# A change to a kernel

A Trainium2 kernel in Tile. Each change is traced through the code before it is run; then its result is given, and at the end why.

## The inputs

From the reference program:

~~~python
D_MODEL = 1024
BATCH = 1
SEQ = 256
DEPTH = 1
N_MIXERS = 2
MLSTM_HEADS = 4
MLSTM_DK = 128
MLSTM_DV = D_MODEL // MLSTM_HEADS
MLSTM_CHUNK = 128
QK_WIDTH = MLSTM_HEADS * MLSTM_DK
V_WIDTH = MLSTM_HEADS * MLSTM_DV
N_GATE_COLS = 4 * MLSTM_HEADS
MLSTM_IN_WIDTH = 2 * QK_WIDTH + 2 * V_WIDTH + N_GATE_COLS
FORGET_BIAS = 3.0
POOL_WINDOWS = (2, 4, 8, 16)
POOL_GROUPS = len(POOL_WINDOWS)
POOL_GROUP_WIDTH = D_MODEL // POOL_GROUPS
D_FF = 4 * D_MODEL
PLE_DIM = 256
N_MLSTM_LAYERS = (DEPTH + N_MIXERS - 1) // N_MIXERS
N_POOL_LAYERS = DEPTH // N_MIXERS
EPS = 1e-6
CHUNK = 64
Q_BLOCK = 128
FOX_HEADS = 8
FOX_HEAD_DIM = 64
FOX_WIDTH = FOX_HEADS * FOX_HEAD_DIM
RWKV_HEADS = 8
RWKV_HEAD_DIM = 64
RWKV_WIDTH = RWKV_HEADS * RWKV_HEAD_DIM
W_LORA = 64
A_LORA = 64
G_LORA = 128
GN_EPS = 64e-5
PEER_HEADS = 8
PEER_N_KEYS = 128
PEER_N_EXPERTS = PEER_N_KEYS * PEER_N_KEYS
PEER_HALF = 128
PEER_TOPK = 16
PEER_TOKEN_BLOCK = 128
DN_ALPHA = (2 * DEPTH) ** 0.25
LN_EPS = 1e-5
def setup_inputs(seed=0):
    out = dict(first_inputs(seed))
    for name, value in second_inputs(seed + 1).items():
        if name != "x":
            out[name + "_2"] = value
    return out
def setup_inputs(seed=0):
    import zlib
    import numpy as np
    out = dict(_drawn_inputs(seed))
    spreads = {}
    factors = {'norm_ple': 5.877,
     'ple_gate_b': 26.945,
     'fox_f_bias_2': 38.144,
     'rwkv_w2_2': 8.0,
     'rwkv_k_k_2': 37.732,
     'rwkv_k_a_2': 3.901,
     'rwkv_ln_g_2': 4.872,
     'rwkv_ln_b_2': 33.527,
     'ln1_b_2': 3.963,
     'ln2_b_2': 5.682}
    for name, (base, spread) in spreads.items():
        noise = np.random.default_rng([zlib.crc32(name.encode()), seed]).standard_normal(out[name].shape)
        drawn = base * np.exp(spread * noise) if base else spread * noise
        out[name] = __import__('jax').numpy.asarray(drawn.astype(out[name].dtype))
    for name, factor in factors.items():
        out[name] = (out[name] * factor).astype(out[name].dtype)
    return out
~~~

## The kernel

This version passes the check below. Parts that the changes do not touch are left out, as marked.

~~~python
import math
from contextlib import ExitStack
from itertools import chain
import concourse.bass as bass
import concourse.tile as tile
from concourse import mybir
from concourse._compat import with_exitstack
F = mybir.dt.float32
R = mybir.dt.float32r
BF = mybir.dt.bfloat16
I32 = mybir.dt.int32
U32 = mybir.dt.uint32
AF = mybir.ActivationFunctionType
OP = mybir.AluOpType
PSUM = bass.MemoryType.PSUM
S, D = 256, 1024
BIG = 1e30
MAN = {mybir.EngineType.DVE}
@with_exitstack
def block_kernel(ctx: ExitStack, tc: tile.TileContext, I, out):
    nc = tc.nc
    V, A, T, G = nc.vector, nc.scalar, nc.tensor, nc.gpsimd
    fixed = ctx.enter_context(tc.tile_pool(name="fixed", bufs=1))
    xap = ctx.enter_context(tc.tile_pool(name="xap", bufs=1))
    wst, xts = ExitStack(), ExitStack()
    const = ctx.enter_context(tc.tile_pool(name="const", bufs=1, side="right"))
    sm = ctx.enter_context(tc.tile_pool(name="sm", bufs=3, side="right"))
    wraw = ctx.enter_context(tc.tile_pool(name="wraw", bufs=4, side="right"))
    WF = 1056
    rings = [(wst.enter_context(tc.tile_pool(name="wsp", bufs=3, side="right")), WF)]
    turn = [0]
    xtp = xts.enter_context(tc.tile_pool(name="xtp", bufs=1, side="right"))
    psA = ctx.enter_context(tc.tile_pool(name="psA", bufs=4, space=PSUM))
    psB = ctx.enter_context(tc.tile_pool(name="psB", bufs=4, space=PSUM))
    rcx = ExitStack()
    rc = rcx.enter_context(tc.tile_pool(name="rwkv_c", bufs=1))
    b1 = ExitStack()
    res = b1.enter_context(tc.tile_pool(name="res", bufs=2))
    jkp = b1.enter_context(tc.tile_pool(name="jkp", bufs=1))
    def pa():
        return psA.tile([128, 512], F, tag="a", name="pa")
    def pb():
        return psB.tile([128, 512], F, tag="b", name="pb")
    def row_major(ap):
        return ap.rearrange("(t p) d -> p t d", p=128)
    mix_row = jkp.tile([8, 128], F, name="mix_row")
    nc.sync.dma_start(out=mix_row, in_=I["norm_mix"][0].rearrange("(k p) -> k p", p=128))
    x0 = res.tile([128, 2, D], F, tag="h", name="x0")
    def x_load(c):
        nc.sync.dma_start(out=x0[:, :, c * 512:(c + 1) * 512], in_=row_major(I["x"][0][:, c * 512:(c + 1) * 512]))
    x_load(0)
    jp = const.tile([128, 128], I32, name="jp")
    G.iota(jp, pattern=[[1, 128]], base=0, channel_multiplier=-1)
    def cmp_const(nm, src, val, op, pool=const):
        t = pool.tile([128, 128], F, name=nm)
        V.tensor_scalar(t, src, float(val), None, op0=op)
        return t
    ident = fixed.tile([128, 128], F, name="ident")
    G.tensor_scalar(ident, jp, 0.0, None, op0=OP.is_equal)
    vec_rows = {}
    vecs_raw = jkp.tile([128, 128], F, name="vecs_raw")
# ... lines 62 to 72 left out
    def bcast(src1d, n):
        return bass.AP(tensor=src1d.tensor, offset=src1d.offset, ap=[[0, 128], [1, n]])
    def row_const(nm, src1d, n, pool=const, **kw):
        t = pool.tile([128, n], F, name=nm, **kw)
        G.dma_start(out=t, in_=bcast(src1d, n))
        return t
# ... lines 79 to 82 left out
    def warm(n):
        ps = pb()
        for _ in range(n):
            T.matmul(ps[:, :128], lhsT=ident, rhs=ident, start=True, stop=True)
    warm(4)
    mix_col = const.tile([128, 8], F, name="mix_col")
    V.tensor_copy(mix_col, mix_ps[:, :8])
    vecs = const.tile([128, 128], F, name="vecs")
    def vec(nm, k):
        if nm == "norm_mix":
            return mix_col[:, k:k + 1]
        c = vec_rows[nm] + k
        return vecs[:, c:c + 1]
    bg_bc = row_const("bg_bc", I["mlstm_b_gates"][0].rearrange("a b -> (a b)"), 16)
    pgb_bc = row_const("pgb_bc", I["ple_gate_b"][0], D, res, tag="row")
    def rsqrt(v, n):
        for y in rsqrt_steps(v, n):
            pass
        return y
    def rsqrt_steps(v, n):
        t = sm.tile([128, n], I32, tag=f"rq0_{n}", name="rq0")
        V.tensor_scalar(t, v.bitcast(I32), 1, None, op0=OP.logical_shift_right)
        yi = sm.tile([128, n], I32, tag=f"rq1_{n}", name="rq1")
        V.tensor_scalar(yi, t, -1.0, float(0x5F3759DF), op0=OP.mult, op1=OP.add)
        y = yi.bitcast(F)
        hv = sm.tile([128, n], F, tag=f"rq2_{n}", name="rq2")
        V.tensor_scalar(hv, v, -0.5, None, op0=OP.mult)
        for it in range(3):
            a = sm.tile([128, n], F, tag=f"rq3_{n}", name="rq3")
# ... lines 112 to 117 left out
            y2 = sm.tile([128, n], F, tag=f"rq4_{n}", name="rq4")
# ... lines 119 to 121 left out
    def rms_stats(h, eps=1e-6, n=D):
        ss = sm.tile([128, 2], F, tag="ss", name="ss")
        for t in range(2):
            junk = jkp.tile([128, D], BF, tag="junk", name="junk")
            A.activation(out=junk, in_=h[:, t], func=AF.Square, accum_out=ss[:, t:t + 1])
        v = sm.tile([128, 2], F, tag="ssv", name="ssv")
        V.tensor_scalar(v, ss, 1.0 / n, eps, op0=OP.mult, op1=OP.add)
        return rsqrt(v, 2)
    def to_T(h, tbs, gain, tag="xt", nk=8, pool=xtp, cs=None, lazy=False, bank=pb):
        x1 = pool.tile([128, nk, S], R, tag=tag + "1", name=tag + "1")
        x2 = pool.tile([128, nk, S], R, tag=tag + "2", name=tag + "2")
# ... lines 133 to 162 left out
    def wload(W, k0, kn, pieces, eng=None, tags=("w1", "w2")):
        cn = sum(n for _, n in pieces)
        raw = wraw.tile([128, WF], F, tag="raw", name="raw")
        ring, width = rings[turn[0] % len(rings)]
        turn[0] += 1
        w1, w2 = (ring.tile([128, width], R, tag=w, name="w") for w in tags)
# ... lines 169 to 177 left out
    def mm3(o, a, b, start, stop):
        (a1, a2), (b1, b2) = a, b
        T.matmul(o, lhsT=a1, rhs=b1, start=start, stop=False)
        T.matmul(o, lhsT=a1, rhs=b2, start=False, stop=False)
        T.matmul(o, lhsT=a2, rhs=b1, start=False, stop=stop)
# ... lines 183 to 207 left out
    def tok_gemm(W, c0, xt, nk=8, bank=pa, **kw):
        ps = [bank(), bank()]
        gemm(W, ((c0, 512),), xt, [(ps[t], t, t, 0, 512) for t in range(2)], nk, **kw)
        return ps
    def split_gemm(xt, load, between):
        ps, ws = [pa(), pa()], []
        for t in range(2):
            for m in range(4):
                if t == 0:
                    ws.append(load(m))
                for i in range(2):
                    k = 2 * m + i
                    ts = slice(t * 128, (t + 1) * 128)
                    mm3(ps[t], (xt[0][:, k, ts], xt[1][:, k, ts]), (ws[m][0][:, i], ws[m][1][:, i]), k == 0, k == 7)
            between(t, ps[t])
    def feat_gemm(W, pieces, xt, bank=None):
        nb = sum(n for _, n in pieces) // 128
        ps = [(bank or pa)() for _ in range((nb + 1) // 2)]
        gemm(W, pieces, xt, [(ps[n // 2][:, (n % 2) * S:(n % 2 + 1) * S], n // 2, None, n * 128, S)
                             for n in range(nb)])
        return ps
    def row_bc(col2, nm):
        ps = pb()
        for t in range(2):
            T.matmul(ps[:, t * 128:(t + 1) * 128], lhsT=col2[:, t:t + 1].to_broadcast([128, 128]),
                     rhs=ident, start=True, stop=True)
        o = jkp.tile([128, S], F, tag="rowbc", name=nm, bufs=2)
        V.tensor_copy(o, ps[:, :S])
        return o
    def logsig(src, n, m):
        ab = sm.tile([128, n, m], F, tag="ls0", name="ls0", bufs=1)
        V.scalar_tensor_tensor(ab, src, -1.0, src, op0=OP.mult, op1=OP.max)
        e = sm.tile([128, n, m], F, tag="ls1", name="ls1", bufs=1)
        A.activation(out=e, in_=ab, func=AF.Exp, scale=-1.0)
        l = sm.tile([128, n, m], F, tag="ls2", name="ls2", bufs=1)
        A.activation(out=l, in_=e, func=AF.Ln, bias=1.0)
        o = sm.tile([128, n, m], F, tag="ls3", name="ls3", bufs=1)
        V.scalar_tensor_tensor(o, src, 0.0, l, op0=OP.min, op1=OP.subtract)
        return o
    w_in = I["mlstm_w_in"][0]
    H = 4
    mx = ExitStack()
    mp = mx.enter_context(tc.tile_pool(name="mlstm", bufs=1))
    mw = mx.enter_context(tc.tile_pool(name="mlstm_w", bufs=2))
# ... lines 252 to 255 left out
    def first_pair(k0):
        if k0 == 2:
            x_load(1)
        pair(k0)
# ... lines 260 to 267 left out
    gT = mp.tile([16, S], F, name="gT")
# ... lines 269 to 272 left out
    js = jkp.tile([128, 128], I32, name="js")
# ... lines 274 to 277 left out
    ones = const.tile([128, 128], F, name="ones")
    V.memset(ones, 1.0)
    gt = mp.tile([128, 2, 16], F, name="gt")
# ... lines 281 to 283 left out
    so = mp.tile([128, 2, D], F, name="so")
    for t in range(2):
        A.activation(out=so[:, t, 512:1024], in_=ops[t], func=AF.Sigmoid, scale=rstd[:, t:t + 1])
    qT = mp.tile([128, H, S], F, name="qT")
    kT = mp.tile([128, H, S], F, name="kT")
# ... lines 289 to 304 left out
    bt = mp.tile([128, 2, 8], F, name="bt")
    V.tensor_copy(bt, bps[:, :16].rearrange("p (t c) -> p t c", t=2))
    gp = mp.tile([128, 2, 2, 8], F, name="gp")
# ... lines 308 to 316 left out
    cm = [mp.tile([8, 128 + S], F, name=f"cm{i}") for i in range(2)]
# ... lines 318 to 330 left out
    mt = mp.tile([128, 2, 8], F, name="mt")
# ... lines 332 to 335 left out
    em = mp.tile([128, 2, 8], F, name="em")
# ... lines 337 to 339 left out
    mask_f = mp.tile([128, 2, 128], F, name="mask_f")
    mask_b = mp.tile([128, 2, 128], F, name="mask_b")
# ... lines 342 to 346 left out
    for h in range(H):
# ... lines 348 to 351 left out
        for d in range(2):
# ... lines 353 to 357 left out
            e = mw.tile([128, 384], F, tag="e", name="e")
# ... lines 359 to 367 left out
            p = mp.tile([128, 384], F, name=f"pt{h}_{d}")
# ... lines 369 to 371 left out
    def pblk(h, d, s, t):
        if d == 0:
            o = t * 128 if s == 0 else 256
        else:
            o = 0 if s == 0 else 128 + t * 128
        return pt[h, d][:, o:o + 128]
    def pairs(d, t):
        return [s for s in range(2) if (s <= t if d == 0 else s >= t)]
    vt = mp.tile([128, 2, H, 257], F, name="vt")
# ... lines 381 to 386 left out
    hh = mp.tile([128, 2, D], F, name="hh")
    hs = mp.tile([128, 8], F, name="hs")
    hv = mp.tile([128, 8], F, name="hv")
    def heads(t, h0):
        for h in (h0, h0 + 1):
            nps = [pa(), pb()]
            rd = sm.tile([128, 2], F, tag="rd", name="rd")
# ... lines 394 to 405 left out
            junk = jkp.tile([128, D], BF, tag="junk", name="junk")
            c = h // 2 * 4 + t * 2 + h % 2
            A.activation(out=junk[:, :256], in_=o, func=AF.Square, accum_out=hs[:, c:c + 1])
    def head_scale(g):
        q = slice(g * 4, g * 4 + 4)
        V.tensor_scalar(hv[:, q], hs[:, q], 1.0 / 256, 1e-6, op0=OP.mult, op1=OP.add)
        return rsqrt(hv[:, q], 4)
    def gated(g, hr):
        for t in range(2):
            for i in range(2):
                hc = slice((2 * g + i) * 256, (2 * g + i + 1) * 256)
                V.scalar_tensor_tensor(hh[:, t, hc], hh[:, t, hc], hr[:, t * 2 + i:t * 2 + i + 1], so[:, t, hc],
                                       op0=OP.mult, op1=OP.mult)
# ... lines 419 to 432 left out
    h1 = res.tile([128, 2, D], F, tag="h", name="h1")
# ... lines 434 to 444 left out
    r2 = sm.tile([128, 2], F, tag="r2", name="r2", bufs=1)
    V.tensor_tensor(r2, rstd, rstd, op=OP.mult)
    with tc.tile_pool(name="mlp", bufs=2) as lp:
        acc = [[pa() for c in range(2)] for t in range(2)]
        def hidden(n0):
            p4 = feat_gemm(I["mlp_w1"][0], ((n0 * 128, 512),), xt, pb)
            s1 = lp.tile([128, 4, S], R, tag="s1", name="s1")
            s2 = lp.tile([128, 4, S], R, tag="s2", name="s2")
            for q in range(2):
                rl = lp.tile([128, 512], F, tag="rl", name="rl")
                A.activation(out=rl, in_=p4[q], func=AF.Relu)
                sq = lp.tile([128, 512], F, tag="sq", name="sq")
# ... lines 457 to 463 left out
        mask4 = rc.tile([128, 2, 2, 128], BF, name="mask4")
# ... lines 465 to 467 left out
        pidx = lp.tile([128, 128], I32, name="pidx", bufs=1)
        G.iota(pidx, pattern=[[0, 128]], base=0, channel_multiplier=1)
        jidx = lp.tile([128, 128], I32, name="jidx", bufs=1)
        G.iota(jidx, pattern=[[1, 128]], base=0, channel_multiplier=0)
        lvl = rc.tile([128, 7, 128], BF, name="lvl")
        for b in range(7):
            xi = lp.tile([128, 128], I32, name="xi", bufs=1)
            xj = lp.tile([128, 128], I32, name="xj", bufs=1)
            V.tensor_scalar(xi, pidx, b, None, op0=OP.logical_shift_right)
            V.tensor_scalar(xj, jidx, b, None, op0=OP.logical_shift_right)
            xf = lp.tile([128, 128], F, name="xf", bufs=1)
            V.tensor_tensor(xf, xi, xj, op=OP.subtract)
            V.tensor_scalar(xj, xj, 1, None, op0=OP.bitwise_and)
            xg = lp.tile([128, 128], F, name="xg", bufs=1)
            V.tensor_scalar(xg, xj, 0.0, None, op0=OP.is_equal)
            if b == 0:
                l0 = lp.tile([128, 128], F, name="l0", bufs=1)
# ... lines 485 to 490 left out
        hsel = rc.tile([128, 2], F, name="hsel")
# ... lines 492 to 494 left out
        dec = rc.tile([128, 129], F, name="dec")
        di = lp.tile([128, 129], I32, name="di", bufs=1)
        G.iota(di, pattern=[[1, 129]], base=0, channel_multiplier=-1)
        EH = math.exp(-0.5)
        V.tensor_scalar(dec, di, 0.0, -EH, op0=OP.is_gt, op1=OP.mult)
        dmid = rc.tile([128, 1], F, name="dmid")
        V.tensor_copy(dmid, dec[:, 64:65])
        V.tensor_scalar(dec, dec, dmid, None, op0=OP.subtract)
# ... lines 503 to 514 left out
        h2 = res.tile([128, 2, D], F, tag="h", name="h2")
# ... lines 516 to 519 left out
    ALPHA = 2.0 ** 0.25
    nf_bc = row_const("nf_bc", I["norm_final"], D, res, tag="row")
    xa = xap.tile([128, 2, D], F, name="xa")
    plx = ExitStack()
    lp = plx.enter_context(tc.tile_pool(name="ple", bufs=1))
    pr = lp.tile([128, 2, 256], F, name="pr")
    nc.sync.dma_start(out=pr, in_=row_major(I["p"][0, 0]))
    p1, p2 = to_T(pr, (0, 1), None, tag="pt", nk=2, pool=lp)
    pw = lp.tile([128, 2, D], F, name="pw")
# ... lines 529 to 535 left out
    fv = fvx.enter_context(tc.tile_pool(name="fox_v", bufs=1, side="right"))
    vF = fv.tile([128, 2, 512], F, name="vF")
    rings[:] = rings * 3 + [(wszx.enter_context(tc.tile_pool(name="wsz", bufs=2, side="right")), D)] * 2
    turn[0] = 0
    h3 = res.tile([128, 2, D], F, tag="h", name="h3")
    Wg = I["ple_gate_w"][0]
    nfs = lp.tile([128, D], F, name="nfs")
    A.activation(out=nfs, in_=nf_bc, func=AF.Copy, scale=ALPHA * math.sqrt(D))
    ss = sm.tile([128, 2, 2], F, tag="ss4", name="ss4")
    def gated(t, c, ps):
        cs = slice(c * 512, (c + 1) * 512)
        z = lp.tile([128, 512], F, tag="z", name="z", bufs=2)
        V.scalar_tensor_tensor(z, ps, rstd[:, t:t + 1], pgb_bc[:, cs], op0=OP.mult, op1=OP.add)
        yield
        A.activation(out=z, in_=z, func=AF.Sigmoid)
        V.tensor_tensor(z, z, pw[:, t, cs], op=OP.mult)
        yield
        V.tensor_tensor(h3[:, t, cs], h2[:, t, cs], z, op=OP.add)
        junk = jkp.tile([128, D], BF, tag="junk", name="junk")
        A.activation(out=junk[:, :512], in_=h3[:, t, cs], func=AF.Square, accum_out=ss[:, t, c:c + 1])
        yield
    def normed(t, ps):
        yield from gated(t, 1, ps)
        v = sm.tile([128, 1], F, tag="lnv", name="lnv")
        V.scalar_tensor_tensor(v, ss[:, t, 0:1], D * 1e-6, ss[:, t, 1:2], op0=OP.add, op1=OP.add)
        rs = rsqrt(v, 1)
        yield
        for c in range(2):
            cs = slice(c * 512, (c + 1) * 512)
            V.scalar_tensor_tensor(xa[:, t, cs], h3[:, t, cs], rs, nfs[:, cs], op0=OP.mult, op1=OP.mult)
            yield
# ... lines 567 to 572 left out
    def norm_next(t, n=1):
        for _ in range(n):
            next(norms[t], None)
    def chained(t, ps):
        norms.append(normed(t, ps))
        if t == 0:
            values_w.append(wload(I["w_in_2"][0], 0, 2, ((1024, 512),)))
            norm_next(0, 5)
        else:
            norm_next(1)
            norm_next(0)
# ... lines 584 to 590 left out
    def values_load(m):
        if m:
            values_w.append(wload(W2, 2 * m, 2, ((1024, 512),), G if m < 3 else V))
        return values_w[m]
    def values(t, ps):
        A.activation(out=vF[:, t], in_=ps, func=AF.Copy)
        if t == 0:
            norm_next(1, 9)
            for k0 in range(0, 8, 2):
                pair(k0, (1,))
# ... lines 601 to 607 left out
    m2 = mid.enter_context(tc.tile_pool(name="mid", bufs=1))
    yf1 = m2.tile([128, 4, S], R, name="yf1")
    yf2 = m2.tile([128, 4, S], R, name="yf2")
    yr = [[m2.tile([128, 4, 128], R, name=f"yr{t}{i}") for i in range(2)] for t in range(2)]
    sgp = mid.enter_context(tc.tile_pool(name="sgp", bufs=1))
    mixp = ExitStack()
    rp = mixp.enter_context(tc.tile_pool(name="rwkv", bufs=1))
    rwx = ExitStack()
    rw = rwx.enter_context(tc.tile_pool(name="rwkv_f", bufs=1))
    RB = 1544
    lo_raw = rw.tile([128, 512], F, name="lo_raw")
    A.dma_start(out=lo_raw[0:64], in_=I["rwkv_w2_2"][0])
    A.dma_start(out=lo_raw[64:128], in_=I["rwkv_a2_2"][0])
    g2 = rp.tile([128, 512], F, name="g2")
    A.dma_start(out=g2, in_=I["rwkv_g2_2"][0])
    w0_bc = rw.tile([128, 512], F, tag="vT", name="w0_bc")
    A.dma_start(out=w0_bc, in_=bcast(I["rwkv_w0_2"][0], 512))
    lng = rp.tile([128, 512], F, name="lng")
    A.dma_start(out=lng, in_=bcast(I["rwkv_ln_g_2"][0], 512))
    lnb = rp.tile([128, 512], F, name="lnb")
    A.dma_start(out=lnb, in_=bcast(I["rwkv_ln_b_2"][0], 512))
    omu = rp.tile([128, 14], F, name="omu")
    m0 = vec_rows["rwkv_mu_2"]
    V.tensor_scalar(omu, vecs[:, m0:m0 + 14], -1.0, 1.0, op0=OP.mult, op1=OP.add)
    fT = fv.tile([8, S], F, name="fT")
    fb = fv.tile([8, 1], F, name="fb")
# ... lines 634 to 650 left out
    lor = rw.tile([128, 2, S], F, name="lor")
    shifted(lor, 1536)
    kT_ = rp.tile([128, 4, S], F, name="kT_")
    shifted(kT_, 512)
    tw = rw.tile([64, S], F, name="tw")
    A.activation(out=tw, in_=lor[0:64, 0], func=AF.Tanh)
    sgl = rp.tile([128, S], F, name="sgl")
    A.activation(out=sgl, in_=lor[:, 1], func=AF.Sigmoid)
    sw = rw.tile([128, 2, 512], F, name="sw")
# ... lines 660 to 664 left out
    aT = rw.tile([128, 4, S], F, name="aT")
# ... lines 666 to 669 left out
    kn = rp.tile([128, 4, S], F, name="kn")
# ... lines 671 to 677 left out
    n2 = sm.tile([128, 16], F, tag="n2", name="n2", bufs=1)
    V.tensor_scalar(n2, ps[:, :16], 1e-24, None, op0=OP.max)
    rn = rw.tile([128, 2, 4, 128], F, tag="rT", name="rn")
# ... lines 681 to 691 left out
    rT = rw.tile([128, 4, S], F, name="rT")
    shifted(rT, 0)
    vT = rw.tile([128, 4, S], F, name="vT")
    shifted(vT, 1024)
    c2 = lambda a: a.rearrange("p (c t) -> p c t", c=2)
    AR = rp.tile([128, 4, 2, 2, 128], F, name="AR")
    sx = rp.tile([128, 4], F, name="sx")
    vtok = rp.tile([128, 2, 512], F, name="vtok")
    bktok = rp.tile([128, 2, 512], F, name="bktok")
    bps = pb()
    for f in range(4):
# ... lines 703 to 707 left out
        Pe = rw.tile([128, 2, 129], F, tag="Pe", name="Pe", bufs=2)
        Pi = rw.tile([128, 2, 129], F, tag="Pi", name="Pi", bufs=2)
# ... lines 710 to 714 left out
        V.tensor_tensor(b_, b_, a_, op=OP.mult)
        V.tensor_tensor(c2(b_), c2(b_), Pi[:, :, 1:129], op=OP.mult)
        V.tensor_scalar(a_, a_, -1.0, vec("rwkv_k_a_2", f), op0=OP.add, op1=OP.mult)
        V.scalar_tensor_tensor(a_, a_, 1.0, k_, op0=OP.add, op1=OP.mult)
# ... lines 719 to 731 left out
    bon = rp.tile([128, 2, 8], F, name="bon")
    V.tensor_copy(bon, bps[:, :16].rearrange("p (t h) -> p t h", t=2))
    foxp = ExitStack()
    fp = foxp.enter_context(tc.tile_pool(name="fox", bufs=1))
    fw = foxp.enter_context(tc.tile_pool(name="fox_w", bufs=2))
    qF = fp.tile([128, 4, S], F, name="qF")
    kF = fp.tile([128, 4, S], F, name="kF")
# ... lines 739 to 744 left out
    fl = fp.tile([128, 2, 8], F, name="fl")
# ... lines 746 to 751 left out
    cn = fp.tile([8, S], F, name="cn")
    cb = fp.tile([72, S], BF, name="cb")
# ... lines 754 to 757 left out
    for i in (1, 2):
        cq = fp.tile([8, S], BF, name=f"cq{i}")
# ... lines 760 to 763 left out
    sel = fp.tile([72, 8], BF, name="sel")
# ... lines 765 to 767 left out
    idb = fp.tile([128, 128], BF, name="idb")
    V.tensor_copy(idb, ident)
    negb = fp.tile([128, 128], BF, name="negb")
    V.tensor_scalar(negb, jp, 0.0, -BIG, op0=OP.is_gt, op1=OP.mult)
    for f in range(4):
        yps = pb()
        for h in (2 * f, 2 * f + 1):
# ... lines 775 to 781 left out
            nm = fw.tile([128, 2], F, tag="nm", name="nm")
            su = fw.tile([128, 2], F, tag="su", name="su")
            P = fw.tile([128, 384], F, tag="P", name="P")
# ... lines 785 to 796 left out
            pT = fw.tile([128, 384], F, tag="pT", name="pT")
# ... lines 798 to 807 left out
    rl_ = mixp.enter_context(tc.tile_pool(name="rwkv_l", bufs=2))
# ... lines 809 to 812 left out
    def build(g):
        MM, Y = {}, {}
        MMs[g], Ys[g] = MM, Y
        for c in range(2):
            ts = slice(c * 128, (c + 1) * 128)
            Y[c] = rl_.tile([128, 4, 128], F, tag="Y", name="Y", bufs=4)
            for h in range(4):
# ... lines 820 to 824 left out
                m = rl_.tile([128, 2, 2, 128], F, tag="MM", name="MM", bufs=16)
# ... lines 826 to 830 left out
    def inverse(g):
        MM, Y, X = MMs[g], Ys[g], {}
        for b in range(1, 7):
            for c in range(2):
# ... lines 835 to 837 left out
                X[c] = rl_.tile([128, 4, 128], F, tag="X", name="X")
                A.activation(out=X[c], in_=q4(px), func=AF.Copy)
            Wm = {}
            for c in range(2):
# ... lines 842 to 844 left out
                Wm[c] = rl_.tile([128, 4, 128], F, tag="Wm", name="Wm")
# ... lines 846 to 853 left out
    def recur(g, c, pa):
# ... lines 855 to 865 left out
        Z = rl_.tile([128, 256], F, tag="Z", name="Z")
# ... lines 867 to 870 left out
        SA = rl_.tile([128, 256], F, tag="SA", name="SA")
        A.activation(out=SA, in_=sp[:, :256], func=AF.Copy)
        if c == 0:
# ... lines 874 to 879 left out
            sn = s0s[g] = rl_.tile([128, 2, 128], F, tag="s0", name="s0", bufs=2)
# ... lines 881 to 895 left out
    def finish(g, c, yp, pa):
        gs = slice(g * 256, (g + 1) * 256)
        vt_ = vtok[:, c, gs]
        yt = rl_.tile([128, 256], F, tag="yt", name="yt")
        h4 = lambda a: a.rearrange("p (h i) -> p h i", h=4)
        bc = lambda a: a[:, :, None].to_broadcast([128, 4, 64])
        st = sm.tile([128, 4, 6], F, tag="gst", name="gst")
        ag = sm.tile([128, 4, 2], F, tag="gag", name="gag")
# ... lines 904 to 907 left out
        va = sm.tile([128, 4], F, tag="gva", name="gva")
        V.tensor_scalar(va, ag[:, :, 1], 64e-5, None, op0=OP.add)
        V.tensor_tensor(h4(yt), h4(yp[:, :256]), bc(ag[:, :, 0]), op=OP.subtract)
        V.tensor_tensor(yt, yt, lng[:, gs], op=OP.mult)
        vb_ = rl_.tile([128, 256], F, tag="gb", name="vb_")
        V.tensor_tensor(h4(vb_), h4(vt_), bc(bon[:, c, g * 4:g * 4 + 4]), op=OP.mult)
        V.tensor_tensor(vb_, vb_, lnb[:, gs], op=OP.add)
        V.tensor_tensor(h4(yt), h4(yt), bc(rsqrt(va, 4)), op=OP.mult)
        V.tensor_tensor(yt, yt, vb_, op=OP.add)
# ... lines 917 to 924 left out
        A.activation(out=yr[c][0][:, ks], in_=p3, func=AF.Copy)
        V.tensor_tensor(yr[c][1][:, ks], p3, yr[c][0][:, ks].bitcast(F), op=OP.subtract)
    sg = sgp.tile([128, 2, 2, D], F, name="sg")
    for c in range(4):
# ... lines 929 to 932 left out
    rings.append((wst.enter_context(tc.tile_pool(name="wsx", bufs=3, side="right")), D))
    def pieces(W, c0, nk):
        return [wload(W, k0, 2, ((c0, 512),)) for k0 in range(0, nk, 2)]
    def tile_gemm(ws, x12, order):
        o = pa()
        for k in order:
            w1, w2 = ws[k // 2]
            mm3(o, (x12[0][:, k], x12[1][:, k]), (w1[:, k % 2], w2[:, k % 2]), k == order[0], k == order[-1])
        return o
# ... lines 942 to 964 left out
    rings.append((wst.enter_context(tc.tile_pool(name="wsy", bufs=2, side="right")), D))
# ... lines 966 to 968 left out
    stp_ = wst.enter_context(tc.tile_pool(name="stage", bufs=4, side="right"))
    def half_T(src, c):
        ps = pb()
        for k in range(4):
            T.transpose(ps[:, k * 128:(k + 1) * 128], src[:, (4 * c + k) * 128:(4 * c + k + 1) * 128], ident)
        return ps.rearrange("p (k t) -> p k t", k=4)
    wo = [pieces(I["w_o_2"][0], 0, 8)]
    mT = []
    for t in range(2):
        h1_, h2_ = [stp_.tile([128, 8, 128], R, tag="st", name=f"st{i}") for i in range(2)]
        mT.append((h1_, h2_))
        for c in range(2):
# ... lines 981 to 986 left out
            A.activation(out=h1_[:, ks], in_=p3, func=AF.Copy)
            V.tensor_tensor(h2_[:, ks], p3, h1_[:, ks].bitcast(F), op=OP.subtract)
    mid.close()
    rcx.close()
    pe_ = ctx.enter_context(tc.tile_pool(name="peer", bufs=1))
    late = ExitStack()
    ub = ctx.enter_context(tc.tile_pool(name="ub", bufs=6))
    tk = late.enter_context(tc.tile_pool(name="topk", bufs=1))
# ... lines 995 to 998 left out
    qp = qx.enter_context(tc.tile_pool(name="query", bufs=1))
    xfx = ExitStack()
    xfp = xfx.enter_context(tc.tile_pool(name="xfp", bufs=1))
# ... lines 1002 to 1004 left out
    xF = xfp.tile([128, 8, S], F, name="xF")
    MMS = (*range(2, 48, 3), *range(50, 86, 4), *range(88, 122, 5))
    utab, vtab = I["peer_u_2"][0], I["peer_v_2"][0]
    io = pe_.tile([128, 128], F, name="io")
    G.iota(io, pattern=[[1, 128]], base=0, channel_multiplier=0, allow_small_or_imprecise_dtypes=True)
    idx_u, ex_all, gate_all, hd_all, sc_all, c_all, tr_all = ({} for _ in range(7))
    for t in range(2):
        idx_u[t] = pe_.tile([128, 128], I32, name=f"idxu{t}")
        ex_all[t] = pe_.tile([128, 2, 128], F, name=f"ex{t}")
        gate_all[t] = pe_.tile([128, 128], F, name=f"gate{t}")
        hd_all[t] = pe_.tile([128, 128], F, name=f"hd{t}")
        c_all[t] = pe_.tile([128, 128], F, name=f"c{t}")
        tr_all[t] = pe_.tile([128, 3, 128], F, name=f"tr{t}")
    sc_all[0] = qp.tile([128, 8, 2, 128], F, name="sc0")
    sc_all[1] = tk.tile([128, 8, 2, 128], F, name="sc1")
    skT = qp.tile([128, 16, 128], F, name="skT")
# ... lines 1021 to 1023 left out
    def keys(h):
        ps = pb()
        for i in range(4):
            T.transpose(ps[:, i * 128:(i + 1) * 128], skr[:, 2 * h + i], ident)
        A.activation(out=skT[:, 2 * h:2 * h + 4], in_=ps.rearrange("p (a b) -> p a b", a=4), func=AF.Copy)
# ... lines 1029 to 1031 left out
    def wq_load(c, tiles):
        for n, w in enumerate(tiles):
            wq[c, n] = w[:, :1024].rearrange("p (k c) -> p k c", k=2)
            nc.sync.dma_start(out=wq[c, n], in_=Wq[n * 256:(n + 1) * 256, c * 512:(c + 1) * 512].rearrange("(k p) c -> p k c", p=128))
    def query(h, t):
        ps = pa()
        for k in range(8):
            for j in range(2):
                w = wq[h // 2, k // 2][:, k % 2, (h % 2) * 256 + j * 128:(h % 2) * 256 + (j + 1) * 128]
                T.matmul(ps[:, j * 128:(j + 1) * 128], lhsT=w, rhs=xF[:, k, t * 128:(t + 1) * 128],
                         start=k == 0 and j == 0, stop=k == 7 and j == 1)
            if k == 3:
                yield
        q = qp.tile([128, 2, 128], F, tag="q", name="q", bufs=2)
        A.activation(out=q, in_=ps[:, :256].rearrange("p (j t) -> p j t", j=2), func=AF.Copy)
        ps = pb()
        for j in range(2):
            T.matmul(ps[:, j * 128:(j + 1) * 128], lhsT=q[:, j], rhs=skT[:, 2 * h + j], start=True, stop=True)
        A.activation(out=sc_all[t][:, h], in_=ps[:, :256].rearrange("p (j k) -> p j k", j=2), func=AF.Copy)
        yield
    x2 = xa
    bst = pe_.tile([128, 2, 2, 6], F, name="bst")
    def add_half(t, c, o):
        z = xa[:, t, c * 512:(c + 1) * 512]
        V.tensor_tensor(z, o, z, op=OP.add)
        V.bn_stats(out=bst[:, t, c], in_=z)
    def first_norm(t):
        ag = sm.tile([128, 2], F, tag="bnag", name="bnag", bufs=2)
        V.bn_aggr(out=ag, in_=bst[:, t])
        v = sm.tile([128, 1], F, tag="lnv", name="lnv")
        V.tensor_scalar(v, ag[:, 1:2], 1e-5, None, op0=OP.add)
        yield
        if t == 0:
            nm = sm.tile([128, 1], F, tag="nmu", name="nmu", bufs=2)
            V.tensor_scalar(nm, ag[:, 0:1], -1.0, None, op0=OP.mult)
        for c in range(2):
            z = xa[:, t, c * 512:(c + 1) * 512]
            g = ln["ln1_g_2"][:, c * 512:(c + 1) * 512]
            if t == 0 and c == 0:
                A.activation(out=z, in_=z, func=AF.Identity, bias=nm)
                G.tensor_tensor(z, z, g, op=OP.mult)
            else:
                V.scalar_tensor_tensor(z, z, ag[:, 0:1], g, op0=OP.subtract, op1=OP.mult)
            yield
        rs = rsqrt(v, 1)
        yield
        for c in range(2):
            z = xa[:, t, c * 512:(c + 1) * 512]
            V.scalar_tensor_tensor(z, z, rs, ln["ln1_b_2"][:, c * 512:(c + 1) * 512], op0=OP.mult, op1=OP.add)
            yield from range(3 if t else 0)
            A.activation(out=xF[:, 4 * c:4 * c + 4, t * 128:(t + 1) * 128], in_=half_T(xa[:, t], c), func=AF.Copy)
            yield
    rings = rings0
    wq_load(0, [wraw.tile([128, WF], F, tag="raw", name="raw") for _ in range(4)])
# ... lines 1086 to 1096 left out
    at0 = ctx.enter_context(tc.tile_pool(name="at0", bufs=1, side="right")).tile([128, 128, 128], F, name="AT0")
# ... lines 1098 to 1100 left out
    ux = uxx.enter_context(tc.tile_pool(name="ux", bufs=3))
    for h in (2, 4, 6):
        keys(h)
    for _ in chain(*(query(h, 0) for h in range(1, 4))):
        pass
    def top8(rows):
        for src, vals, idx in rows:
            V.max(out=vals[:, 0:8], in_=src)
            yield
        for src, vals, idx in rows:
            V.max_index(out=idx[:, 0:8], in_max=vals[:, 0:8], in_values=src)
            yield
    def next8(rows):
        rest = {}
        for i, (src, vals, idx) in enumerate(rows):
            rest[i] = tk.tile([128, src.shape[-1]], F, tag=f"rest{src.shape[-1]}", name="rest", bufs=2)
            V.match_replace(out=rest[i], in_to_replace=vals[:, 0:8], in_values=src, imm_value=-3.0e38)
            yield
        for i, (src, vals, idx) in enumerate(rows):
            V.max(out=vals[:, 8:16], in_=rest[i])
            yield
        for i, (src, vals, idx) in enumerate(rows):
            V.max_index(out=idx[:, 8:16], in_max=vals[:, 8:16], in_values=rest[i])
            yield
    ready = set()
    def places(ti, nh):
        tif = tk.tile([128, 2, 2, 16], F, tag="tif", name="tif")[:, :nh]
        V.tensor_copy(tif, ti)
        return tif
    def candidates(tv, nh, w):
        cand = tk.tile([128, 512], F, tag="cand", name="cand")[:, :nh * w * w].rearrange("p (h a b) -> p h a b", h=nh, a=w)
        for h in range(nh):
            V.tensor_tensor(cand[:, h], tv[:, h, 0, :w, None].to_broadcast([128, w, w]),
                            tv[:, h, 1, None, :w].to_broadcast([128, w, w]), op=OP.add)
        return cand
    def experts(t, h0, nh, bp, tif, a, b, w):
        n = b - a
        flat = lambda tag, m, dt=F: tk.tile([128, m], dt, tag=tag, name=tag)
        split = lambda x: x.rearrange("p j h k -> p j (h k)")
        pi = flat("pi", 64, U32)[:, :2 * nh * n].rearrange("p (j h k) -> p j h k", j=2, h=nh)
        V.tensor_scalar(pi[:, 0], bp[:, :, a:b], w.bit_length() - 1, None, op0=OP.logical_shift_right)
        yield
        V.tensor_scalar(pi[:, 1], bp[:, :, a:b], w - 1, None, op0=OP.bitwise_and)
        yield
        pf = flat("pf", 64)[:, :2 * nh * n].rearrange("p (j m) -> p j m", j=2)
        V.tensor_copy(pf, split(pi))
        yield
        oh = [flat(f"oh{j}", 512)[:, :nh * n * w] for j in range(2)]
        for j in range(2):
            V.tensor_tensor(oh[j].rearrange("p (m a) -> p m a", a=w), pf[:, j, :, None].to_broadcast([128, nh * n, w]),
                            io[:, None, 0:w].to_broadcast([128, nh * n, w]), op=OP.is_equal)
            yield
        for h in range(nh):
            for j in range(2):
                o = oh[j][:, h * n * w:(h + 1) * n * w].rearrange("p (m a) -> p m a", a=w)
                V.tensor_tensor(o, o, tif[:, h, j, None, :w].to_broadcast([128, n, w]), op=OP.mult)
                yield
        cs = slice(h0 * 16 + a, (h0 + nh - 1) * 16 + b)
        ex = ex_all[t][:, :, cs]
        for j in range(2):
            V.tensor_reduce(out=ex[:, j], in_=oh[j].rearrange("p (m a) -> p m a", a=w), op=OP.add, axis=mybir.AxisListType.X)
            yield
        V.scalar_tensor_tensor(idx_u[t][:, cs], ex[:, 0], 128.0, ex[:, 1], op0=OP.mult, op1=OP.add)
        yield
    def select(t, h0, nh, early=False):
        hs = slice(h0 * 16, (h0 + nh) * 16)
        sc = sc_all[t]
        tv = tk.tile([128, 2, 2, 16], F, tag="tv", name="tv")[:, :nh]
        ti = tk.tile([128, 2, 2, 16], U32, tag="ti", name="ti")[:, :nh]
        bs = tk.tile([128, 2, 16], F, tag="bs", name="bs")[:, :nh]
        bp = tk.tile([128, 2, 16], U32, tag="bp", name="bp")[:, :nh]
        best = lambda cand: [(cand[:, h].rearrange("p a b -> p (a b)"), bs[:, h], bp[:, h]) for h in range(nh)]
        for h in range(nh):
            rows = [(sc[:, h0 + h, j], tv[:, h, j], ti[:, h, j]) for j in range(2)]
            yield from top8(rows)
            if early:
                tif = tk.tile([128, 1, 2, 8], F, tag="tif8", name="tif8")
                V.tensor_copy(tif, ti[:, :, :, :8])
                yield from top8(best(candidates(tv, 1, 8)))
                yield from experts(t, h0, 1, bp, tif, 0, 8, 8)
                yield
            yield from next8(rows)
        tif = places(ti, nh)
        yield
        cand = candidates(tv, nh, 16)
        yield
        yield from top8(best(cand))
        yield from next8(best(cand))
        nm = tk.tile([128, 2], F, tag="nm", name="nm")[:, :nh]
        V.tensor_scalar(nm, bs[:, :, 0], -1.0, None, op0=OP.mult)
        su = tk.tile([128, 2], F, tag="su", name="su")[:, :nh]
        gate = gate_all[t][:, hs].rearrange("p (h k) -> p h k", h=nh)
        for h in range(nh):
            A.activation(out=gate[:, h], in_=bs[:, h], func=AF.Exp, bias=nm[:, h:h + 1], accum_out=su[:, h:h + 1])
        yield from experts(t, h0, nh, bp, tif, 8 if early else 0, 16, 16)
        ready.update((t, h0 + h) for h in range(nh))
        V.reciprocal(out=su, in_=su)
        yield
        V.tensor_tensor(gate, gate, su[:, :, None].to_broadcast([128, nh, 16]), op=OP.mult)
        yield
    def u_tile(t, s):
        if t:
            return ring1[0].tile([128, D], F, tag="u", name="u1", bufs=13)
        if s % 3 == 2:
            return ux.tile([128, D], F, tag="u", name="ust")
        return ub.tile([128, D], R, tag="u", name="u").bitcast(F)
    def gather(dst, tab, idx, s):
        G.indirect_dma_start(out=dst, out_offset=None, in_=tab,
                             in_offset=bass.IndirectOffsetOnAxis(ap=idx[:, s:s + 1], axis=0))
    def u_mm(t, s):
        u = u_tile(t, s)
        gather(u, utab, idx_u[t], s)
        uT, xT = ux.tile([128, D], F, tag="uT", name="uT", bufs=2), xF[:, :, :128]
# ... lines 1214 to 1223 left out
    def u_diag(o, t, s):
        jk = ub.tile([128, D], BF, tag="jk", name="jk", bufs=1)
        V.scalar_tensor_tensor(jk[:, :128], o[:, :128], 1.0, ident, op0=OP.mult, op1=OP.mult,
                               accum_out=hd_all[t][:, s:s + 1])
    def u_dot(t, s):
        u = u_tile(t, s)
        gather(u, utab, idx_u[t], s)
        jk = ub.tile([128, D], BF, tag="jk", name="jk", bufs=1)
        V.scalar_tensor_tensor(jk, u, 1.0, x2[:, t], op0=OP.mult, op1=OP.mult,
                               accum_out=hd_all[t][:, s:s + 1])
    def slots_T(t, a, i, n=128):
        ps = pb()
        T.transpose(ps[:n, :128], a, ident)
        A.activation(out=tr_all[t][:n, i], in_=ps[:n, :128], func=AF.Copy, scale=-1.0 if i == 1 else 1.0)
    def weights(t, a, b):
        c_ = c_all[t][:, a:b]
        A.activation(out=c_, in_=hd_all[t][:, a:b], func=AF.Gelu)
        V.tensor_tensor(c_, c_, gate_all[t][:, a:b], op=OP.mult)
    def spread_low(t, q):
        g = AT[t][:, q * 4:q * 4 + 4]
        for n in range(4):
            A.activation(out=g[:, n], in_=io, func=AF.Square, bias=tr_all[t][:, 1, q * 4 + n:q * 4 + n + 1])
        A.activation(out=g, in_=g, func=AF.Relu, scale=-1.0, bias=1.0)
    def spread(t, q):
        g = AT[t][:, q * 4:q * 4 + 4]
        ps = pb()
        e1 = gt_.tile([128, 4, 128], F, tag="e1", name="e1")
        both = q % 3 == 0
        if not both:
            V.tensor_tensor(e1, tr_all[t][:, 0, q * 4:q * 4 + 4, None].to_broadcast([128, 4, 128]),
                            io[:, None, :].to_broadcast([128, 4, 128]), op=OP.is_equal)
        for i in range(4):
            n = q * 4 + i
            c_ = tr_all[t][:, 2, n:n + 1]
            if both:
                V.tensor_scalar(e1[:, i], io, tr_all[t][:, 0, n:n + 1], c_, op0=OP.is_equal, op1=OP.mult)
            else:
                A.activation(out=e1[:, i], in_=e1[:, i], func=AF.Copy, scale=c_)
            T.matmul(ps[:, i * 128:(i + 1) * 128], lhsT=g[:, i], rhs=e1[:, i], start=True, stop=True)
        A.activation(out=g, in_=ps.rearrange("p (t i) -> p t i", t=4), func=AF.Copy)
    ring1 = []
    def v_load(s):
        v = u_tile(1, s)
        gather(v, vtab, idx_u[1], s)
        return v
    def v_add(s, v):
        z = x2[:, 1]
        V.scalar_tensor_tensor(z, v, c_all[1][:, s:s + 1], z, op0=OP.mult, op1=OP.add)
    def advance(gen, n=1):
        for _ in range(n):
            next(gen, None)
    def paced(gen, steps, n):
        for i in range(n):
            advance(gen, steps * (i + 1) // n - steps * i // n)
            yield
    ONE, TWO = 31, 47
    def others():
        for h in range(4, 8):
            for _ in query(h, 0):
                yield from pause(4)
        yield from first_norm(1)
        for h in range(8):
            for _ in query(h, 1):
                yield from pause(3)
    def pause(n):
        yield from range(n)
    for n, _ in enumerate(select(0, 0, 1, True)):
        if n == 40:
# ... lines 1292 to 1295 left out
    s2 = chain(select(0, 2, 1), select(0, 3, 1), *(select(0, h, 2) for h in (4, 6)), select(1, 0, 2))
    later = chain(paced(s1, ONE, 4), paced(s2, 2 * ONE, 27), paced(s2, TWO, 24), paced(s2, 2 * TWO, 58))
    due = {}
    L0 = 88
    AT = [at0]
# ... lines 1301 to 1303 left out
    for n in range(128):
# ... lines 1305 to 1309 left out
        if n in MMS:
            due[n + 5] = (u_mm(0, n), 0, n)
        else:
            u_dot(0, n)
        if n in due:
# ... lines 1315 to 1326 left out
    gt_ = ctx.enter_context(tc.tile_pool(name="onehot", bufs=2, side="right"))
    def h_tile(name):
        return wraw.tile([128, WF], F, tag="raw", name=name)[:, :D]
    ring1.append(ctx.enter_context(tc.tile_pool(name="ring1", bufs=1, side="right")))
# ... lines 1331 to 1333 left out
    def spread_next(f, it, t, *a):
        q = next(it, None)
        if q is not None:
            f(t, q, *a)
    held, to_load, to_add = {}, iter(range(128)), iter(range(128))
    def vload():
        n = next(to_load, None)
        if n is not None:
            held[n] = h_tile("w") if n % 5 in (1, 3) else ub.tile([128, D], R, tag="u", name="w").bitcast(F)
            nc.sync.dma_start(out=held[n], in_=vtab[n * 128:(n + 1) * 128, :])
    def dense():
        n = next(to_add, None)
        if n is None:
            return
        vload()
        w = held.pop(n)
        for c in range(2):
            T.matmul(acc[c], lhsT=AT[0][:, :, n], rhs=w[:, c * 512:c * 512 + 512], start=n == 0, stop=n == 127)
    s2 = chain(*(select(1, h, 2) for h in (2, 4, 6)))
    SEL, LOW, AHEAD = 64, 24, 9
    later = chain(paced(s2, TWO, 18), paced(s2, 2 * TWO, SEL - 18))
    LAST = 244
    def blocks_at(n):
        for _ in range((n - LOW) * 128 // (LAST - LOW), (n + 1 - LOW) * 128 // (LAST - LOW)):
            dense()
    for n in range(128):
# ... lines 1360 to 1372 left out
        if n == SEL:
            advance(s2, 1000)
            late.close()
            vd = ctx.enter_context(tc.tile_pool(name="vd", bufs=1))
# ... lines 1377 to 1382 left out
    st = pe_.tile([128, 2, 2, 6], F, name="st")
    o2 = out[0].rearrange("(t p) d -> t p d", p=128)
    def half_sum(c):
        z = x2[:, 0, c * 512:c * 512 + 512]
        V.scalar_tensor_tensor(z, z, ALPHA, acc[c], op0=OP.mult, op1=OP.add)
        yield
        V.bn_stats(out=st[:, 0, c], in_=z)
        yield
    def last_norm(t):
        z = x2[:, t]
        ag = sm.tile([128, 2], F, tag="bnag", name="bnag", bufs=2)
        V.bn_aggr(out=ag, in_=st[:, t])
        v = sm.tile([128, 1], F, tag="lnv", name="lnv")
        V.tensor_scalar(v, ag[:, 1:2], 1e-5, None, op0=OP.add)
        nm = sm.tile([128, 1], F, tag="nmu", name="nmu", bufs=2)
        V.tensor_scalar(nm, ag[:, 0:1], -1.0, None, op0=OP.mult)
        for c in range(2):
            cs = slice(c * 512, c * 512 + 512)
            if t and c:
                V.scalar_tensor_tensor(z[:, cs], z[:, cs], ag[:, 0:1], ln["ln2_g_2"][:, cs], op0=OP.subtract, op1=OP.mult)
            else:
                A.activation(out=z[:, cs], in_=z[:, cs], func=AF.Identity, bias=nm)
# ... lines 1405 to 1416 left out
    END = 118
# ... lines 1418 to 1431 left out
        V.bn_stats(out=st[:, 1, c], in_=x2[:, 1, c * 512:c * 512 + 512])
# ... lines 1433 to 1435 left out
_INS = ["x", "p", "norm_mix", "norm_mlp", "norm_ple", "norm_final", "mlstm_w_in", "mlstm_b_gates",
# ... lines 1437 to 1441 left out
_OUT = ((1, S, D), "float32")
def kernel(**inputs):
# ... lines 1444 to 1450 left out
    for name in _INS:
        a = _np.ascontiguousarray(inputs[name])
        arrays[f"in_{name}_dram"] = a
        args[name] = nc.dram_tensor(f"in_{name}_dram", a.shape, _mybir.dt.from_np(a.dtype), kind="ExternalInput").ap()
    out = nc.dram_tensor("out_0_dram", _OUT[0], _mybir.dt.from_np(_np.dtype(_OUT[1])), kind="ExternalOutput").ap()
# ... lines 1456 to 1460 left out
~~~

## The check

Each version is built for the chip and then run in the instruction-level simulator with its race detector on. The run must end, and the outputs must be finite and agree with the reference within bounds. A version can fail by a data race, a semaphore race, a deadlock, NaN or inf, wrong values, a read of memory that it has not written, or a refusal by the build. The simulator fills memory that was never written with NaN and refuses most reads of bytes that still belong to an earlier tile. Tile gives a tile its slot at its first write; tiles of one tag take their slots in the order in which the code first writes them, while other ready work may be reordered; a deadlock over slots is found when the kernel is built.

## Change 1, to the kernel above

~~~diff
--- before.py
+++ after.py
@@ -1007,6 +1007,8 @@
     utab, vtab = I["peer_u_2"][0], I["peer_v_2"][0]
     io = pe_.tile([128, 128], F, name="io")
     G.iota(io, pattern=[[1, 128]], base=0, channel_multiplier=0, allow_small_or_imprecise_dtypes=True)
+    iob = tk.tile([128, 16], BF, name="iob")
+    V.tensor_copy(iob, io[:, :16])
     idx_u, ex_all, gate_all, hd_all, sc_all, c_all, tr_all = ({} for _ in range(7))
     for t in range(2):
         idx_u[t] = pe_.tile([128, 128], I32, name=f"idxu{t}")
@@ -1124,42 +1126,68 @@
             yield
     ready = set()
     def places(ti, nh):
-        tif = tk.tile([128, 2, 2, 16], F, tag="tif", name="tif")[:, :nh]
+        tif = tk.tile([128, 2, 2, 16], BF, tag="tif", name="tif")[:, :nh]
         V.tensor_copy(tif, ti)
         return tif
-    def candidates(tv, nh, w):
-        cand = tk.tile([128, 512], F, tag="cand", name="cand")[:, :nh * w * w].rearrange("p (h a b) -> p h a b", h=nh, a=w)
+    def candidates(tv, nh):
+        cand = tk.tile([128, 2, 112], F, tag="cand", name="cand")[:, :nh]
         for h in range(nh):
-            V.tensor_tensor(cand[:, h], tv[:, h, 0, :w, None].to_broadcast([128, w, w]),
-                            tv[:, h, 1, None, :w].to_broadcast([128, w, w]), op=OP.add)
+            for a0, a1, w, o in ((0, 4, 16, 0), (4, 16, 4, 64)):
+                n = (a1 - a0) * w
+                V.tensor_tensor(cand[:, h, o:o + n].rearrange("p (a b) -> p a b", b=w),
+                                tv[:, h, 0, a0:a1, None].to_broadcast([128, a1 - a0, w]),
+                                tv[:, h, 1, None, :w].to_broadcast([128, a1 - a0, w]), op=OP.add)
         return cand
+    def candidates8(tv):
+        cand = tk.tile([128, 64], F, tag="cand8", name="cand8")
+        V.tensor_tensor(cand.rearrange("p (a b) -> p a b", a=8), tv[:, 0, 0, :8, None].to_broadcast([128, 8, 8]),
+                        tv[:, 0, 1, None, :8].to_broadcast([128, 8, 8]), op=OP.add)
+        return cand[:, None, :]
     def experts(t, h0, nh, bp, tif, a, b, w):
         n = b - a
-        flat = lambda tag, m, dt=F: tk.tile([128, m], dt, tag=tag, name=tag)
-        split = lambda x: x.rearrange("p j h k -> p j (h k)")
-        pi = flat("pi", 64, U32)[:, :2 * nh * n].rearrange("p (j h k) -> p j h k", j=2, h=nh)
-        V.tensor_scalar(pi[:, 0], bp[:, :, a:b], w.bit_length() - 1, None, op0=OP.logical_shift_right)
-        yield
-        V.tensor_scalar(pi[:, 1], bp[:, :, a:b], w - 1, None, op0=OP.bitwise_and)
-        yield
-        pf = flat("pf", 64)[:, :2 * nh * n].rearrange("p (j m) -> p j m", j=2)
-        V.tensor_copy(pf, split(pi))
-        yield
-        oh = [flat(f"oh{j}", 512)[:, :nh * n * w] for j in range(2)]
-        for j in range(2):
-            V.tensor_tensor(oh[j].rearrange("p (m a) -> p m a", a=w), pf[:, j, :, None].to_broadcast([128, nh * n, w]),
-                            io[:, None, 0:w].to_broadcast([128, nh * n, w]), op=OP.is_equal)
-            yield
-        for h in range(nh):
-            for j in range(2):
-                o = oh[j][:, h * n * w:(h + 1) * n * w].rearrange("p (m a) -> p m a", a=w)
-                V.tensor_tensor(o, o, tif[:, h, j, None, :w].to_broadcast([128, n, w]), op=OP.mult)
-                yield
+        m = 2 * nh * n
+        flat = lambda tag, k, dt=F: tk.tile([128, k], dt, tag=tag, name=tag)
+        hj = lambda x: x[:, :m].rearrange("p (h j k) -> p h j k", h=nh, j=2)
+        pi, i = flat("pi", 64, U32), bp[:, :, a:b]
+        pi = hj(pi)
+        pb_ = flat("pf", 64, BF)
+        pf = hj(pb_)
+        if w == 8:
+            V.tensor_scalar(pi[:, :, 0], i, 3, None, op0=OP.logical_shift_right)
+            yield
+            V.tensor_scalar(pi[:, :, 1], i, 7, None, op0=OP.bitwise_and)
+            yield
+            V.tensor_copy(pf, pi)
+            yield
+        else:
+            pj = hj(flat("pj", 64, U32))
+            V.tensor_scalar(pi[:, :, 0], i, 4, None, op0=OP.logical_shift_right)
+            yield
+            V.tensor_scalar(pj[:, :, 0], i, 2, None, op0=OP.logical_shift_right)
+            yield
+            V.scalar_tensor_tensor(pf[:, :, 0], pj[:, :, 0], -12.0, pi[:, :, 0], op0=OP.add, op1=OP.max)
+            yield
+            V.tensor_scalar(pi[:, :, 1], i, 15, None, op0=OP.bitwise_and)
+            yield
+            V.tensor_scalar(pj[:, :, 1], i, 12, None, op0=OP.bitwise_and)
+            yield
+            V.scalar_tensor_tensor(pj[:, :, 1], i, 64.0, pj[:, :, 1], op0=OP.is_ge, op1=OP.mult)
+            yield
+            V.tensor_tensor(pf[:, :, 1], pi[:, :, 1], pj[:, :, 1], op=OP.subtract)
+            yield
+        oh = flat("oh", 1024, BF)[:, :m * w]
+        V.tensor_tensor(oh.rearrange("p (m a) -> p m a", a=w), pb_[:, :m, None].to_broadcast([128, m, w]),
+                        iob[:, None, 0:w].to_broadcast([128, m, w]), op=OP.is_equal)
+        yield
+        o = oh.rearrange("p (g k a) -> p g k a", k=n, a=w)
+        V.tensor_tensor(o, o, tif[:, :, :, None, :w].rearrange("p h j o w -> p (h j) o w").to_broadcast([128, 2 * nh, n, w]),
+                        op=OP.mult)
+        yield
         cs = slice(h0 * 16 + a, (h0 + nh - 1) * 16 + b)
         ex = ex_all[t][:, :, cs]
-        for j in range(2):
-            V.tensor_reduce(out=ex[:, j], in_=oh[j].rearrange("p (m a) -> p m a", a=w), op=OP.add, axis=mybir.AxisListType.X)
-            yield
+        V.tensor_reduce(out=ex.rearrange("p j (h k) -> p h j k", h=nh), in_=oh.rearrange("p (h j k a) -> p h j k a", h=nh, j=2, a=w),
+                        op=OP.add, axis=mybir.AxisListType.X)
+        yield
         V.scalar_tensor_tensor(idx_u[t][:, cs], ex[:, 0], 128.0, ex[:, 1], op0=OP.mult, op1=OP.add)
         yield
     def select(t, h0, nh, early=False):
@@ -1169,20 +1197,20 @@
         ti = tk.tile([128, 2, 2, 16], U32, tag="ti", name="ti")[:, :nh]
         bs = tk.tile([128, 2, 16], F, tag="bs", name="bs")[:, :nh]
         bp = tk.tile([128, 2, 16], U32, tag="bp", name="bp")[:, :nh]
-        best = lambda cand: [(cand[:, h].rearrange("p a b -> p (a b)"), bs[:, h], bp[:, h]) for h in range(nh)]
+        best = lambda cand: [(cand[:, h], bs[:, h], bp[:, h]) for h in range(nh)]
         for h in range(nh):
             rows = [(sc[:, h0 + h, j], tv[:, h, j], ti[:, h, j]) for j in range(2)]
             yield from top8(rows)
             if early:
-                tif = tk.tile([128, 1, 2, 8], F, tag="tif8", name="tif8")
+                tif = tk.tile([128, 1, 2, 8], BF, tag="tif8", name="tif8")
                 V.tensor_copy(tif, ti[:, :, :, :8])
-                yield from top8(best(candidates(tv, 1, 8)))
+                yield from top8(best(candidates8(tv)))
                 yield from experts(t, h0, 1, bp, tif, 0, 8, 8)
                 yield
             yield from next8(rows)
         tif = places(ti, nh)
         yield
-        cand = candidates(tv, nh, 16)
+        cand = candidates(tv, nh)
         yield
         yield from top8(best(cand))
         yield from next8(best(cand))
@@ -1276,7 +1304,7 @@
         for i in range(n):
             advance(gen, steps * (i + 1) // n - steps * i // n)
             yield
-    ONE, TWO = 31, 47
+    ONE, TWO = 32, 46
     def others():
         for h in range(4, 8):
             for _ in query(h, 0):
@@ -1288,7 +1316,7 @@
     def pause(n):
         yield from range(n)
     for n, _ in enumerate(select(0, 0, 1, True)):
-        if n == 40:
+        if n == 37:
             add_half(1, 0, o1[0])
     add_half(1, 1, o1[1])
     qs = others()
~~~

### Trace

1. The diff, hunk by hunk.
 - Setup: new tile `iob` [128,16] BF in `tk`, copied from `io`.
 - `places`: `tif` becomes BF.
 - `candidates`: `cand` is now [128,2,112] F, filled in two blocks. `candidates8` is new, tag `cand8`, 64 wide.
 - `experts`: the index layout changes from j,h,k to h,j,k. `pf` is BF, `pj` is a new U32 tag, and one `oh` of 1024 BF replaces `oh0`/`oh1`. There is one equality, one multiply and one reduce.
 - `select`: `best` drops its rearrange, `tif8` is BF, and `candidates8` is used in the early path.
 - Pacing: `ONE, TWO` go 31,47 -> 32,46, and the `add_half` trigger goes 40 -> 37.
 No semaphore or PSUM allocation is written by hand.

2. `iob`. `V.tensor_copy(iob, io[:, :16])` follows `G.iota(io...)`, so the written tile orders the two engines. Values 0..15 are exact in BF. Does anything read it after `late.close()`? Its only reader is `experts`, and `advance(s2, 1000)` drains the last selects before the close. `spread` reads `io`, which lives in `pe_`. Closed.

3. Does the pruned grid lose a winner? `tv` rows are sorted descending, so pair (a,b) is beaten or matched by (a+1)(b+1)-1 others, and a top-16 pair needs (a+1)(b+1) <= 16. For a in 0..3 all 16 b are kept. For a=4, b+1 <= 3, and four are kept. The last row, a=15, needs b=0, which is kept. For the early top 8, the 8x8 grid holds every pair with product <= 8. Only exact ties could choose differently.

4. Are all 112 columns written? The block (0,4,16,0) gives n=64, columns 0..63. The block (4,16,4,64) gives n=48, columns 64..111. `V.max` and `match_replace` read exactly 112. With nh=1 the slice `[:, :nh]` leaves only half 0, and only that half is read. `rest112` has bufs=2 and at most two rows, so every `rest[i]` has a slot. `cand[:, None, :]` gives [128,1,64] and `cand[:, 0]` is [128,64]. Closed.

5. Decoding position i with w=16.
 - i=0: i>>4=0, (i>>2)-12=-12, max 0; b=0.
 - i=63: 3 against 15-12=3, so a=3; b=15-0=15.
 - i=64: 4 against 16-12=4, so a=4; b=0.
 - i=79: 4 against 19-12=7, so a=7; b=15-12=3. Direct: 4+15//4=7, 15%4=3.
 - i=111: 6 against 27-12=15, so a=15; b=15-(111&12=12)=3.
 Could i<64 choose the wrong operand? For q=i>>2 in 0..15, q-12 is at most q>>2 (q=15: 3 and 3). Right.
 Could -12 wrap in U32? The Trainium skill's VectorE page states fp32 internal compute with integer operands converted, and the max happens before the write to BF `pf`, so the stored result is nonnegative. `is_ge` 64 times `pj` writes `pj` over its own `in1`, element for element at identical addresses, so no shifted overlap arises. The bitwise and shift ops use U32 in and out with integer immediates.

6. Layout. `hj` takes the first m=2*nh*n elements: 64 for nh=2, n=16; 32 for nh=1, n=16; 16 in the early half. `pj` and `pi` hold 64 each. `pi[:, :, 0]` is [128,nh,n], matching `bp[:, :, a:b]`. Both j planes of `pf` are written before `pb_[:, :m]` is read. `oh` uses m*w = 64*16 = 1024, exactly its size, and 16*8 = 128 in the early half.
 Multiply: `o` is [128, 2nh, n, w], g running as h*2+j. `tif` has h step 32 and j step 16, so (h j) merges at step 16; for `tif8`, h has size 1 and j step 8. Group g thus meets `tif[h,j]`. Each one-hot picks one of 0..127, exact in BF.

7. Are the operands legal? The multiply needs three free dims per operand; the Trainium skill on DVE operands names the tensor-tensor layout as three 3-D patterns, and partitions are counted separately. The reduce input is h,j,k,a, four free dims, within the 4-D tensor layout of the SBUF page; it is also wholly contiguous. Its output is h,j,k with steps 16,128,1. Does `ex` split by h? `cs` spans 32 columns for nh=2, n=16, and 8 for nh=1, n=8. Both match h*k. Is the sum a low-precision accumulation? `ex_all` is F and the sum has one nonzero term, so the output is full precision and exact. All operands are in SBUF on VectorE.

8. Readiness of `idx_u` before the gathers. Yields in non-early nh=1: 4+6 for the row stage, 2, 2+3, experts 7+4=11, 2, total 30. Against ONE=32 there is slack. nh=2: 20+2+(4+6)+11+2=45 against TWO=46. By the old code these were 29 against 31 and 46 against 47, the same margins.
 Running `later`: 4 trips give 32 steps to s1 (its definition is left out; a one-head select needs 30). Trips 4..30 give 64 steps, covering heads 2 and 3 (60), and head 2 is finished after 30 steps, near trip 16, before slot 32. Trips 31..54 bring 110, needing 105 for heads 4,5, before slot 64. Trips 55..112 bring 202, needing 195; heads 6,7 need 150, near trip 80, before slot 96.
 Second loop: 46 steps by 18 covers heads 2,3 of t=1, needed at 32. Then 92 steps over 46 trips reach 138 at trip 64 against 135, and heads 4,5 are done before 64. The gather loop bodies are partly left out, but the budgets hold.

9. The trigger. Early select has 4+2+7+1+6=20, then 2, 5, 11, 2 = 40 yields, so enumerate reaches 39 and n==37 fires once. `add_half(1,0,o1[0])` runs once before `add_half(1,1,...)`, so `bst[:,1,0]` is filled. A missed trigger would leave it unwritten; it is not missed.

10. Slots and space. Every `tk` tag has one live user at a time, since the selects are chained. `cand` falls 2048 -> 896 bytes, the `oh` pair 4096 -> 2048, and the large `rest` pair 2048 -> 896. Added are `cand8` 256, `pj` 256 and `iob` 32. The pool shrinks. `tif8` is read by early `experts` and is done before the later `tif`. In-place `oh` multiply and reduce are ordered through the same tile.

11. Weighing. No place gives a fault. The riskiest new access is the merged multiply and reduce over h,j,k, closed by the matching `tif` steps and the F output `ex`. The riskiest arithmetic is the two-block decode, closed by the checks at i=63, 64, 79 and 111. What remains is the builder's acceptance of the four-dim reduce view. The forecast is a pass.

Verdict before the run: it passes the check (chance of passing: 90 in 100).

### Result

The version passed the check. It also gave the right result on a Trainium2 chip.

## Why change 1 passed

A near version read memory that it had not written, or went out of bounds:

~~~text
RuntimeError: Attempt to read data for sbuf tensor bst_6420 (id: 1010) accessed memory that's potentially conflicting with
  - yf2_3657 (line 610, id: 598)
~~~

From that version to this one:

~~~diff
--- before.py
+++ after.py
@@ -1305,5 +1305,5 @@
             advance(gen, steps * (i + 1) // n - steps * i // n)
             yield
-    ONE, TWO = 31, 47
+    ONE, TWO = 32, 46
     def others():
         for h in range(4, 8):
@@ -1317,5 +1317,5 @@
         yield from range(n)
     for n, _ in enumerate(select(0, 0, 1, True)):
-        if n == 40:
+        if n == 37:
             add_half(1, 0, o1[0])
     add_half(1, 1, o1[1])
~~~

The easiest break is a side effect tied to a yield count. `for n, _ in enumerate(select(0, 0, 1, True))` calls `add_half(1, 0, o1[0])` only at one value of `n`, and the change alters how often `select` yields.

Old early select: 4 + 2 + 10 + 1 + 6 + 2 + 5 + 10 + 2 = 42 yields, `n` 0 to 41, so `if n == 40` fired. New: both `experts` calls change, to 7 for `w == 8` and 11 for `w == 16`, giving 4 + 2 + 7 + 1 + 6 + 2 + 5 + 11 + 2 = 40 yields, `n` 0 to 39. `if n == 37` fires once.

The near version had the same yields but kept `n == 40`, so `add_half(1, 0, ...)` never ran and the `bn_stats` into `bst[:, 1, 0]` never happened. `V.bn_aggr(out=ag, in_=bst[:, t])` for t = 1 then read bytes that still belonged to `yf2`, a tile of the closed `mid` pool, as the message says. The deciding rule, that such a read is refused, comes from the check and its message; the missing write comes from the code.

`ONE, TWO` is not what protects `bst`: one-head and two-head selects need 30 and 45 steps, which 31 and 47 also cover.

The trace in hindsight. The forecast was right. Step 9 decided it: its 40 yields, last `n` of 39 and unwritten `bst[:,1,0]` after a missed trigger all recount correctly, and name the near version's failure. Step 8 rested partly on left-out lines: the definition of `s1` and the gather loop bodies. Its counts of 30 and 45 steps recount. Step 11 named the builder's acceptance of the four-dim reduce view as the open doubt; the build and the correct run on the chip settle it. It ranked the merged multiply and reduce as riskiest and left out the trigger that step 9 had closed.

To carry over. When a change adds or removes `yield` lines in a generator whose consumer acts at a fixed `n`, recount the total yields and check that the index is still reached. An index never reached silently drops a write that a later instruction reads.
